# A change to a kernel

A Trainium2 kernel in raw Bass. Each change is traced through the code before it is run; then its result is given, and at the end why.

## The inputs

From the reference program:

~~~python
D_MODEL = 1024
BATCH = 1
SEQ = 256
DEPTH = 1
MEM_TOKENS = 256
EPS = 1e-6
MLA_HEADS = 8
MLA_NOPE = 64
MLA_ROPE = 32
MLA_V = 64
MLA_Q_RANK = 256
MLA_KV_RANK = 128
ROPE_BASE = 10000.0
Q_BLOCK = 128
HY_WIDTH = D_MODEL - MLA_HEADS * MLA_V
HY_ORDER = 2
HY_DIRS = 2
HY_BANDS = 16
HY_EMB = 1 + 2 * HY_BANDS
HY_FFN = 64
HY_TARGET = 1e-2
HY_FAST_PCT = 0.3
HY_SLOW_PCT = 1.5
OFF_Q = 0
OFF_KV = OFF_Q + MLA_Q_RANK
OFF_KR = OFF_KV + MLA_KV_RANK
OFF_HY = OFF_KR + MLA_ROPE
IN_COLS = OFF_HY + 3 * HY_WIDTH
MEM_HEADS = 4
MEM_HEAD_DIM = D_MODEL // MEM_HEADS
N_GROUPS = 4
EXPERTS_PER_GROUP = 8
TOP_K_IN_GROUP = 2
D_EXPERT = 256
D_MIX = D_MODEL
D_LRU = D_MIX // 2
D_ATTN = D_MIX - D_LRU
N_LRU_BLOCKS = 8
LRU_BLOCK = D_LRU // N_LRU_BLOCKS
CONV_WIDTH = 4
LRU_C = 8.0
N_HEADS = 8
HEAD_DIM = D_ATTN // N_HEADS
MOBA_BLOCK = 256
MOBA_TOPK = 3
Q_CHUNK = 32
REL_BUCKETS = 32
REL_MAX_DIST = 128
N_EXPERTS = N_GROUPS * EXPERTS_PER_GROUP
EXPERT_TOPK = 2
MOE_ROWS = 128
N_MOD = 6
def setup_inputs(seed=0):
    out = dict(first_inputs(seed))
    for name, value in second_inputs(seed + 1).items():
        if name != "x":
            out[name + "_2"] = value
    return out
def setup_inputs(seed=0):
    import zlib
    import numpy as np
    out = dict(_drawn_inputs(seed))
    spreads = {}
    factors = {'q_norm_g': 2.975,
     'hy_freq': 5.737,
     'attn_out_g': 3.166,
     'hy_out_g': 2.954,
     'cross_norm_g': 8.0,
     'mem_norm_g': 5.685,
     'ffn_norm_g': 3.702,
     'b_route_group': 7.656,
     'b_route_expert': 4.25,
     'final_norm_g': 20.798,
     'b_ada_2': 3.617,
     'conv_b_2': 8.0,
     'w_gate_a_2': 3.259,
     'b_gate_a_2': 64.0,
     'b_gate_x_2': 23.312,
     'rel_bias_2': 2.814,
     'norm_lru_g_2': 94.589,
     'norm_attn_g_2': 79.118,
     'ln1_b_2': 2.69,
     'b_router_group_2': 38.42,
     'b_router_expert_2': 60.756,
     'ln2_b_2': 2.76}
    for name, (base, spread) in spreads.items():
        noise = np.random.default_rng([zlib.crc32(name.encode()), seed]).standard_normal(out[name].shape)
        drawn = base * np.exp(spread * noise) if base else spread * noise
        out[name] = __import__('jax').numpy.asarray(drawn.astype(out[name].dtype))
    for name, factor in factors.items():
        out[name] = (out[name] * factor).astype(out[name].dtype)
    return out
~~~

## The kernel

This version passes the check below. Parts that the changes do not touch are left out, as marked.

~~~python
from contextlib import ExitStack
import concourse.bass as bass
import numpy as np
from concourse import mybir
F32 = mybir.dt.float32
F32R = mybir.dt.float32r
I32 = mybir.dt.int32
ALU = mybir.AluOpType
ACT = mybir.ActivationFunctionType
AXX = mybir.AxisListType.X
P = 128
S = 256
D = 1024
KD = D // P
TT = S // P
H1, NOPE, ROPE, VD = 8, 64, 32, 64
QR, KVR = 256, 128
LAT = QR + KVR + ROPE
HW = 512
ORDER = 2
EMB, FFN = 33, 64
XH, XHD = 4, 256
# ... lines 23 to 27 left out
SORTED = NPAIR + WIN
NX = NPAIR // WIN
RING = 4
SLOT = 3 * KD * FE
EPS1, EPS2 = 1e-6, 1e-5
ALPHA = float(2.0 ** 0.25)
LRU_C = 8.0
# ... lines 35 to 51 left out
NCOL = _n
# ... lines 53 to 58 left out
NTAB = _n
def _tables():
# ... lines 61 to 85 left out
    scale = (NOPE + ROPE) ** -0.5
# ... lines 87 to 102 left out
    filt = np.concatenate([split(sinm), split(cos0)], 1).astype(f)
# ... lines 104 to 107 left out
    feat = np.zeros((P, S), f)
    feat[:EMB] = z
# ... lines 110 to 114 left out
    onehot = np.zeros((P, 2 * S), f)
    onehot[bucket, np.arange(2 * S)] = 1
    return t, dft, filt, feat, onehot
UNITS = [("filt", 2048 + 2048 + 512 + 256 + 256 + 64 + 64), ("lat", KD * LAT), ("hy0", KD * HW), ("hy1", KD * HW), ("hy2", KD * HW),
# ... lines 119 to 121 left out
                           "ada8", "ada9")]
UNITS1 = len(UNITS)
UNITS2 = [(n, 4096) for n in ("win0", "ada10", "ada11", "win2", "win3", "win1", "win4", "wp0", "wp1")]
PLACE = {n: i for i, (n, _) in enumerate(UNITS)}
MOE_AT = [UNITS1, UNITS1 + NE + len(UNITS2)]
# ... lines 127 to 134 stand in the diff
    STAGES += ([(f"ada{_h}", 1)] if _h < 6 else []) + [(f"pT{_h}", 1)] \
        + ([(f"adac{_h}", 1)] if _h < 6 else []) + ([(f"sc{_h + 2}", 1)] if _h + 2 < H1 else []) + [(f"pv{_h}", 1)]
    if _h == 2:
        STAGES += [("cv0", 2)]
    if _h == 5:
        STAGES += [("zs1", 4)]
STAGES += [("cv1", 2), ("memT", 4), ("mk", 4), ("mv", 4), ("mixT", 4), ("wo", 4), ("cT", 4), ("mq", 4),
           ("xs0", 1), ("xs1", 1)]
for _h in range(XH):
    STAGES += ([(f"ada{6 + _h}", 1)] if _h < 2 else []) + [(f"xT{_h}", 1)] \
        + ([(f"adac{6 + _h}", 1)] if _h < 2 else []) + ([(f"xs{_h + 2}", 1)] if _h + 2 < XH else []) + [(f"xv{_h}", 1)]
STAGES += [("mo", 4)]
# ... lines 147 to 150 left out
STAGES += _moe_stages(1)
STAGES += [("ada10", 1), ("ada11", 1)]
# ... lines 153 to 191 left out
def two_blocks(nc, A, out):
    ctx = ExitStack()
    with ctx:
# ... lines 195 to 197 left out
        def sem(name):
            if name not in made:
                made[name] = ctx.enter_context(nc.semaphore(name))
            return made[name]
        tab = sb("tab", [P, NTAB])
        col = sb("col", [P, NCOL])
        X = sb("X", [P, TT, D])
# ... lines 205 to 210 left out
        mod = sb("mod", [P, 48])
        cm = sb("cm", [P, KD, 32])
        AR = 17408
        with ExitStack() as again:
            def twice(name, shape):
                return again.enter_context(nc.sbuf_tensor(name, shape, F32))
            ring = twice("ring", [P, RING, SLOT])
# ... lines 218 to 222 left out
        bank = [ctx.enter_context(nc.psum_tensor(f"bank{i}", [P, 512], F32)) for i in range(8)]
        bias_rows = nc.dram_tensor("bias_rows", (H1, 2 * S), F32, kind="Internal").ap()
        def three(ap, a):
            return ap.rearrange("p (a b) -> p a b", a=a)
        HT = three(HTf[:, :], KD)
        XN = three(XNf[:, :], TT)
        def T(name, rows=P):
            return tab[0:rows, TAB_AT[name]:TAB_AT[name] + dict(TABS)[name]]
        def C(name, k=0, w=1, rows=P):
            return col[0:rows, COL_AT[name] + k:COL_AT[name] + k + w]
# ... lines 233 to 236 left out
            assert used["st"] <= 352
            return st[:, used["st"] - n:used["st"]]
        def area(at, n):
            assert at + n <= AR
            return arena[:, at:at + n]
# ... lines 242 to 248 stand in the diff
        k_c0 = [area(6144 + 2560 * n, 512) for n in range(ORDER)]
        filt_f, filt_b = area(6656, 512), area(7168, 512)
        env = three(area(7680, 1024), 2)
        hytok = area(9216, 3072).rearrange("p (t w c) -> p t w c", t=TT, w=3)
        Z = hytok[:, :, 2, :]
# ... lines 254 to 257 left out
        arg, turn = area(13568, 256), area(13824, 256)
        lat = three(area(14336, TT * LAT), TT)
        latTb = three(area(15360, 1024), 4)
        h1, h2 = area(16384, 256), area(16640, 256)
# ... lines 262 to 268 left out
        low_x, low_m = three(XNf[:, :], KD), three(area(12288, 2048), KD)
        QX, oT = three(area(0, 2048), KD), three(area(2048, 2048), KD)
        xsT, ysT = three(area(0, KD * SORTED), KD), three(area(KD * SORTED, KD * SORTED), KD)
        at = 2 * KD * SORTED
# ... lines 273 to 302 left out
        def take(pe, stage, j=0):
            b, use = place(stage, j)
            assert use == taken[b], (stage, j, taken)
            taken[b] += 1
            if use:
                pe.wait_ge(sem(f"bank_free{b}"), use)
            return bank[b]
        def full(last, stage, j=0):
            last.then_inc(sem(f"bank_full{place(stage, j)[0]}"), 1)
        def got(eng, stage, j=0):
            b, use = place(stage, j)
            eng.wait_ge(sem(f"bank_full{b}"), use + 1)
            return bank[b]
# ... lines 316 to 320 left out
        def expert_banks(b):
            base = place(f"yTa{b}", 0)[0]
            at = [bank[(base + i) % 8] for i in range(6)]
            return at[4], at[5], at[0:2], at[2:4]
        def slot(i):
            return i % RING
        def arrived(eng, name):
            i = PLACE[name]
            eng.wait_ge(sem(f"slot_full{slot(i)}"), 16 * (i // RING + 1))
            return ring[:, slot(i), :]
        def vacated(sp, i):
# ... lines 332 to 334 left out
            for b, m in enumerate(MOE_AT):
                if m <= prev < m + NE:
                    sp.wait_ge(sem(f"down_done{b + 1}"), prev - m + 1)
# ... lines 338 to 341 left out
            sp.wait_ge(sem(f"bank_full{b}"), use + 1)
# ... lines 343 to 351 left out
        def high(act, name, chunks):
            arrived(act, name)
            for c in chunks:
                if c >= 2:
                    if name in ("wp0", "wp1") and c == 3:
                        got(act, f"wpa{name[2]}", 1)
                    else:
                        act.wait_ge(sem("w_used"), 2 * SPLIT.index(name) + c - 1 - (name == "wp1"))
                w, h = part_at(name, c)
                nc.scalar.activation(R(h), w, ACT.Copy).then_inc(sem("w_high"), 1)
        def low(dve, name, chunks):
            for c in chunks:
                dve.wait_ge(sem("w_high"), chunks_to(name, c))
                w, h = part_at(name, c)
                nc.vector.tensor_tensor(R(w), w, R(h), ALU.subtract).then_inc(sem("w_low"), 1)
        def ada_sum(i):
            return ring[:, slot(PLACE[f"ada{i}"]), 4096:4608]
        ssq_x, rstd_x = stat(2), stat(2)
# ... lines 370 to 384 left out
        sp_l, sp8 = stat(28), stat(4)
        sp8n = stat(4)
# ... lines 387 to 403 left out
        def _(sp):
            def load(i, src, width):
                vacated(sp, i)
                sp.dma_start(ring[:, slot(i), 0:width], src).then_inc(sem(f"slot_full{slot(i)}"), 16)
            def experts(b):
# ... lines 409 to 414 left out
                with sp.Fori(RING, NE - RING + 1, RING) as e0:
                    for r in range(RING):
                        s = slot(base + r)
                        src = w[bass.ds(e0 + r, 1)].rearrange("a p f -> p (a f)")
                        sp.wait_ge(sem(f"gu_done{b + 1}"), e0 + (r - RING + 1))
                        sp.dma_start(ring[:, s, 0:GU], src[:, 0:GU]).then_inc(sem(f"slot_full{s}"), 16)
                        sp.wait_ge(sem(f"down_done{b + 1}"), e0 + (r - RING + 1))
                        sp.dma_start(ring[:, s, GU:SLOT], src[:, GU:SLOT]).then_inc(sem(f"slot_down{r}"), 16)
                s = slot(base)
                sp.wait_ge(sem("routed"), b + 1)
                n = sp.value_load(tabi[0:1, 48:49], min_val=0, max_val=NX - 1)
                sp.wait_ge(sem(f"down_done{b + 1}"), NE - RING + 1)
                with sp.If(n > 0):
                    with sp.Fori(0, n) as j:
                        e = sp.value_load(tabi[0:1, bass.ds(40 + j, 1)], min_val=0, max_val=NE - 1)
                        sp.wait_ge(sem(f"extra_down{b + 1}"), j + 1)
                        sp.dma_start(ring[:, s, :], w[bass.ds(e, 1)].rearrange("a p f -> p (a f)")
# ... lines 432 to 445 stand in the diff
                                 ).then_inc(sem("skip"), 16)
            n = experts(0)
            for i, (name, width) in enumerate(UNITS2):
                if slot(MOE_AT[0] + NE + i) == slot(MOE_AT[0]) and i < RING:
                    sp.wait_ge(sem("extra_down1"), n + 1)
                load(MOE_AT[0] + NE + i, A[name], width)
            experts(1)
            sp.wait_ge(sem("stored"), 16 * TT)
        @block.tensor
        def _(pe):
            mm, tr = nc.tensor.matmul, nc.tensor.transpose
            def transposed(stage, src, n, ready_sem):
                ps = [take(pe, stage, j) for j in range(n // 2)]
# ... lines 459 to 465 left out
            def banks_of(stage):
                return [(stage, j) for j in range(4)]
# ... lines 468 to 475 left out
            def token_out(stage, units, x, x_low, src, banks=((0, 1), (2, 3)), between=lambda c: None):
                for name, js in zip(units, banks):
                    cols = dict(UNITS + UNITS2)[name] // KD
                    for c in range(CHUNKS):
                        if c == 0:
                            ps = [take(pe, stage, j) for j in js]
                        ready(pe, *src[c])
                        pe.wait_ge(sem("w_low"), chunks_to(name, c))
                        wl, wh = part_at(name, c)
                        for a in range(2):
                            k = 2 * c + a
                            for t in range(TT):
                                tok = slice(t * P, (t + 1) * P)
                                last = three_pass(ps[t][:, 0:cols], ((x[:, k, tok], x_low[:, k, tok]), (wh[:, a, :], wl[:, a, :])),
                                                  k == 0, k == KD - 1)
                                if k == KD - 1:
                                    full(last, stage, js[t])
                        if c < 2:
                            last.then_inc(sem("w_used"), 1)
                        between(c)
            def channel_out(stage, units, x, x_low, src):
                for u, name in enumerate(units):
                    ps = [take(pe, stage, 2 * u + i) for i in range(2)]
                    for c in range(CHUNKS):
                        channel_chunk(stage, u, name, c, ps, x, x_low, src)
            def channel_chunk(stage, u, name, c, ps, x, x_low, src):
# ... lines 502 to 504 left out
                for a in range(2):
                    k = 2 * c + a
                    for i in range(4):
# ... lines 508 to 511 left out
                        if k == KD - 1 and i % 2:
                            full(last, stage, 2 * u + i // 2)
                if c < 2:
                    last.then_inc(sem("w_used"), 1)
            fw = ring[:, slot(PLACE["filt"]), :]
            w3, sin_m, cos_0 = fw[:, 0:2048], three(fw[:, 4096:4608], TT), three(fw[:, 4608:4864], TT)
            feat, fw1, fw2 = fw[0:EMB, 4864:5120], fw[0:EMB, 5120:5184], fw[0:FFN, 5184:5248]
# ... lines 519 to 527 stand in the diff
                for t in range(TT):
                    ps = take(pe, f"hyT{third}", t)
                    for i in range(4):
                        last = tr(ps[:, i * P:(i + 1) * P], conv_t[:, i, t * P:(t + 1) * P], ident)
                    full(last, f"hyT{third}", t)
            def filters(n):
                pe.wait_ge(sem("sine"), 2)
                pe.wait_ge(sem("h2_one"), 1)
                for t in range(TT):
                    for d in range(2):
                        ps = take(pe, f"f3_{n}", 2 * t + d)
                        c = (2 * n + d) * HW
                        full(mm(ps[:, :], h2[0:FFN + 1, t * P:(t + 1) * P], w3[0:FFN + 1, c:c + HW],
# ... lines 541 to 548 stand in the diff
                    for t in range(TT):
                        last = mm(ps[:, :], m[:, t, :], src[:, t, :], start=t == 0, stop=t == TT - 1)
                    full(last, f"sp{n}", j)
            def z_spectrum(n):
                if n == 0:
# ... lines 554 to 557 left out
                for f in range(TT):
                    for j, m in ((2 * f, fwd_c), (2 * f + 1, fwd_s)):
                        ps = take(pe, f"zs{n}", j)
                        for t in range(TT):
                            last = mm(ps[:, :], m[:, t, f * P:(f + 1) * P], Z[:, t, :], start=t == 0, stop=t == TT - 1)
                        full(last, f"zs{n}", j)
            def convolve(n):
                pe.wait_ge(sem("product"), TT * (n + 1))
                for t in range(TT):
                    ps = take(pe, f"cv{n}", t)
                    for f in range(TT):
                        mm(ps[:, :], inv_c[:, f, t * P:(t + 1) * P], spec_r[:, f, :], start=f == 0, stop=False)
                        last = mm(ps[:, :], inv_s[:, f, t * P:(t + 1) * P], spec_i[:, f, :],
                                  start=False, stop=f == TT - 1)
                    full(last, f"cv{n}", t)
            def ada(i):
                w = three(arrived(pe, f"ada{i}")[:, 0:4096], KD)
                ps = take(pe, f"ada{i}")
                for k in range(KD):
                    g = 32 * (k % 4)
                    last = mm(ps[g:g + 32, :], cm[:, k, :], w[:, k, :], start=k < 4, stop=k >= 4)
                full(last, f"ada{i}")
            def ada_col(i):
                ready(pe, f"ada{i}")
                ps = take(pe, f"adac{i}")
# ... lines 583 to 597 stand in the diff
            for j, srcs in ((0, (lat[:, :, 0:P], lat[:, :, P:QR])), (1, (lat[:, :, QR:QR + KVR], krb))):
                ps = take(pe, "latT", j)
                for a, src in enumerate(srcs):
                    for t in range(TT):
                        last = tr(ps[:, a * S + t * P:a * S + (t + 1) * P], src[:, t, :], ident)
                full(last, "latT", j)
            channel_out("hy2", ["hy2"], HT, low_x, banks_of("hT"))
            hyena_tok(1)
            w = arrived(pe, "mla")
            wq, wk, wv = three(w[:, 0:2048], 2), w[:, 2048:2560], w[:, 2560:3072]
            for j in range(2):
                ready(pe, "latT", j)
            for j in range(4):
                ps = take(pe, "uq", j)
# ... lines 612 to 648 left out
            pe.wait_ge(sem("cm"), 1)
# ... lines 650 to 712 left out
            def moe(b):
# ... lines 714 to 786 left out
                def step(e, r, count, first=()):
# ... lines 788 to 792 left out
                    pe.wait_ge(sem(f"slot_full{slot(base + r)}"), count)
# ... lines 794 to 823 left out
                down(ring[:, slot(base + NE - 1), :]).then_inc(sem(f"down_done{b}"), 1)
# ... lines 825 to 1001 left out
        def _(act):
            A_ = nc.scalar.activation
            steps = [0]
            def link(ins):
                steps[0] += 1
                ins.then_inc(sem("act_step"), 1)
                act.wait_ge(sem("act_step"), steps[0])
# ... lines 1009 to 1018 left out
            def channel_evac(stage, dst, n, scale, bias=None, even=0):
                for j in range(even, n, 2):
                    ps = got(act, stage, j)
                    for a in range(2):
                        k = 2 * j + a
                        src = ps[:, a * S:(a + 1) * S]
                        if scale is None:
                            last = A_(dst[:, k, :], src, ACT.Copy)
                        elif bias is None:
                            last = A_(dst[:, k, :], src, ACT.Copy, scale=scale(k))
# ... lines 1029 to 1048 stand in the diff
                for j in range(2):
                    ps = got(act, f"hy{third}", j)
                    for a in range(2):
                        i = 4 * third + 2 * j + a
                        A_(conv_t[:, 2 * j + a, :], ps[:, a * S:(a + 1) * S], ACT.Identity,
                           scale=C("hy_conv_w", 12 + i), bias=C("hy_conv_b", i)).then_inc(sem("mid_tap"), 1)
            def decays(n):
                for t in range(TT):
                    for d in range(2):
                        i = 4 * n + 2 * t + d
                        if i >= 2:
                            act.wait_ge(sem("parts"), i - 1)
                        c = (2 * n + d) * HW
                        A_(env[:, i % 2, :], dec[:, c:c + HW], ACT.Exp, scale=T("negt")[:, t:t + 1]
                           ).then_inc(sem("env"), 1)
            def high_evac(stage, dst, n, scale, bias=None):
                for j in range(n):
                    ps = got(act, stage, j)
                    for a in range(2):
                        k = 2 * j + a
                        src = ps[:, a * S:(a + 1) * S]
                        if scale is None:
                            last = A_(R(dst[:, k, :]), src, ACT.Copy)
                        elif bias is None:
                            last = A_(R(dst[:, k, :]), src, ACT.Copy, scale=scale(k))
                        else:
                            last = A_(R(dst[:, k, :]), src, ACT.Identity, scale=scale(k), bias=bias(k))
                    last.then_inc(sem("x_high"), 1)
            def copies(stage, dsts):
                for j, dst in enumerate(dsts):
                    ps = got(act, stage, j)
                    free(A_(dst, ps[:, :], ACT.Copy), stage, j)
            def spectra(n):
                copies(f"sp{n}", [k_c[n][:, 0, :], k_c[n][:, 1, :], k_s[n][:, 0, :], k_s[n][:, 1, :], k_c0[n]])
# ... lines 1083 to 1105 stand in the diff
            hyena_conv(1)
            ps = got(act, "latT", 0)
            A_(latTb[:, 0, :], ps[:, 0:S], ACT.Copy, scale=C("q_norm_g", 0))
            free(A_(latTb[:, 1, :], ps[:, S:2 * S], ACT.Copy, scale=C("q_norm_g", 1)), "latT", 0)
            ps = got(act, "latT", 1)
            A_(latTb[:, 2, :], ps[:, 0:S], ACT.Copy, scale=C("kv_norm_g"))
            free(A_(latTb[:, 3, :], ps[:, S:2 * S], ACT.Copy), "latT", 1)
            high(act, "hy2", (2, 3))
            copies("hyT1", [hytok[:, t, 1, :] for t in range(TT)])
            hyena_conv(2)
# ... lines 1116 to 1132 left out
            act.dma_start(XN, A["mem"].rearrange("(t p) d -> p t d", p=P)).then_inc(sem("mem_in"), 16)
# ... lines 1134 to 1170 left out
            for h in range(XH):
# ... lines 1172 to 1175 left out
                for t in range(TT):
                    last = A_(prob[:, h % 2, t, :], ps[:, t * S:(t + 1) * S], ACT.Exp, bias=xmax[:, h, t:t + 1],
                              scale=float(XHD ** -0.5), accum_out=xsum[:, h, t:t + 1])
# ... lines 1179 to 1196 left out
            def moe(b):
# ... lines 1198 to 1204 left out
                for t in range(TT):
                    A_(R(xn_high[:, t, :]), XN[:, t, :], ACT.Copy).then_inc(sem("xn_high"), 1)
                act.wait_ge(sem("g_diff"), b)
                A_(gex, cand4, ACT.Exp).then_inc(sem("g_exp"), 1)
# ... lines 1209 to 1211 left out
                A_(ex2, m2, ACT.Exp).then_inc(sem("e_exp"), 1)
# ... lines 1213 to 1234 left out
                def silu(e):
                    act.wait_ge(sem(f"gsum{b}"), e + 1)
                    A_(sg, gu_sum[:, 0:2 * WIN], ACT.Silu).then_inc(sem(f"silu{b}"), 1)
# ... lines 1238 to 1262 left out
                with act.If(n > 0):
                    with act.Fori(0, n) as j:
# ... lines 1265 to 1267 left out
                        A_(sg, gu_sum[:, 0:2 * WIN], ACT.Silu).then_inc(sem(f"extra_s{b}"), 1)
# ... lines 1269 to 1272 left out
                for j in range(8):
                    ps = got(act, (f"yTa{b}", f"yTb{b}")[j // 4], j % 4)
                    A_(R(ytok[:, j // 2, (j % 2) * 512:(j % 2 + 1) * 512]), ps[:, :], ACT.Copy,
                       scale=pair_w[:, j // 2:j // 2 + 1]).then_inc(sem("x_high"), 1)
# ... lines 1277 to 1290 left out
            A_(dev_f, eps_f, ACT.Sqrt, scale=float(1 / (EPS2 * ALPHA ** 2))).then_inc(sem("dev"), 1)
# ... lines 1292 to 1295 left out
            act.wait_ge(sem("mod"), 1)
# ... lines 1297 to 1308 left out
            for j in range(2):
                ps = got(act, "xl", j)
                for a in range(2):
                    i = 2 * j + a
                    A_(xc[:, i, :], ps[:, a * S:(a + 1) * S], ACT.Identity, scale=C("conv_w_2", 12 + i),
                       bias=C("conv_b_2", i)).then_inc(sem("last_tap"), 1)
# ... lines 1315 to 1324 left out
            act.wait_ge(sem("lam"), 1)
# ... lines 1326 to 1334 left out
            A_(th[:, :, :], th[:, :, :], ACT.Sqrt).then_inc(sem("mult"), 1)
# ... lines 1336 to 1344 left out
            def attention_out(i):
# ... lines 1346 to 1349 left out
                A_(R(aoT[:, i, :]), ps[:, 0:S], ACT.Copy, scale=C("norm_attn_g_2", i)).then_inc(sem("x_high"), 1)
# ... lines 1351 to 1355 left out
            for h in range(H1):
# ... lines 1357 to 1366 left out
                if h == 3:
                    copies("g1r", [g1row[:, 0:512], g1row[:, 512:1024]])
                    act.wait_ge(sem("lru_out"), 1)
                    for i in range(4):
                        A_(R(loT[:, i, :]), hh[:, i, :], ACT.Copy, scale=C("norm_lru_g_2", i)).then_inc(sem("lo_g"), 1)
# ... lines 1372 to 1377 left out
                if h == 6:
                    high(act, "wp0", (3,))
                    act.wait_ge(sem("zeros"), 1)
# ... lines 1381 to 1396 left out
            A_(dev_n[2][:, 0:1], ssq_z, ACT.Sqrt, scale=1.0 / D, bias=eps_2).then_inc(sem("dev"), 1)
# ... lines 1398 to 1402 left out
        def _(dve):
            V = nc.vector
            steps = [0]
            def link(ins):
                steps[0] += 1
                ins.then_inc(sem("dve_step"), 1)
                dve.wait_ge(sem("dve_step"), steps[0])
# ... lines 1410 to 1413 left out
            def normalised(tag, src, dst, rstd, done):
                dve.wait_ge(sem("roots"), upto(ROOTS, tag))
                for t in range(TT):
                    V.tensor_scalar(dst(t), src(t), rstd[:, t:t + 1], None, ALU.mult).then_inc(sem("normed"), 1)
                norm_done(done)
# ... lines 1419 to 1439 left out
            def low_evac(stage, hi, dst, n, scale, bias=None, early=True):
                if not early:
                    got(dve, stage, n - 1)
                for j in (range(n) if isinstance(n, int) else n):
                    x_highs[0] += 1
                    ps = got(dve, stage, j)
                    dve.wait_ge(sem("x_high"), x_highs[0])
                    for a in range(2):
                        k = 2 * j + a
                        src = ps[:, a * S:(a + 1) * S]
                        if scale is None:
                            last = V.tensor_tensor(R(dst[:, k, :]), src, R(hi[:, k, :]), ALU.subtract)
                        elif bias is None:
                            last = V.scalar_tensor_tensor(out=R(dst[:, k, :]), in0=src, scalar=scale(k), in1=R(hi[:, k, :]),
                                                          op0=ALU.mult, op1=ALU.subtract)
                        else:
                            link(V.tensor_scalar(dst[:, k, :], src, scale(k), bias(k), ALU.mult, ALU.add))
                            last = V.tensor_tensor(R(dst[:, k, :]), dst[:, k, :], R(hi[:, k, :]), ALU.subtract)
                    free(last, stage, j)
            def sine_argument(stage, bias, freq):
                ps = got(dve, stage)
                y, n = arg[0:FFN, :], turn[0:FFN, :]
                free(V.tensor_scalar(y, ps[0:FFN, 0:S], C(bias, 0, 1, FFN), freq, ALU.add, ALU.mult), stage)
                ready(dve, stage)
                link(V.tensor_scalar(n, y, float(1 / TWO_PI), MAGIC, ALU.mult, ALU.add))
                link(V.tensor_scalar(n, n, MAGIC, None, ALU.subtract))
# ... lines 1466 to 1494 stand in the diff
                    free(V.tensor_copy(lat[:, t, :], ps[:, 0:LAT]), "lat", t)
                    ready(dve, "lat", t)
                dve.wait_ge(sem("zeros"), 1)
                kr, kc, ks = lat[:, :, QR + KVR:LAT], three(T("kcos"), TT), three(T("ksin"), TT)
                hf = ROPE // 2
                link(V.tensor_tensor(krb[:, :, 64:96], kr, kc, ALU.mult))
                link(V.tensor_tensor(krb[:, :, 96:96 + hf], kr[:, :, hf:ROPE], ks[:, :, 0:hf], ALU.mult))
                link(V.tensor_tensor(krb[:, :, 96 + hf:128], kr[:, :, 0:hf], ks[:, :, hf:ROPE], ALU.mult))
                link(V.tensor_tensor(krb[:, :, 64:96], krb[:, :, 64:96], krb[:, :, 96:128], ALU.add))
                V.tensor_copy(krb[:, :, 96:128], krb[:, :, 64:96]).then_inc(sem("lat_n"), 1)
            def modulation(i):
                ps = got(dve, f"adac{i}")
                m = mod[:, 4 * i:4 * i + 4]
                free(V.tensor_tensor(m, ps[:, 0:4], C("b_ada_2", 4 * i, 4), ALU.add), f"adac{i}")
            def outer_taps(third):
                for j in range(2):
                    ps = got(dve, f"hy{third}", j)
                    for a in range(2):
                        i = 4 * third + 2 * j + a
                        u, c = ps[:, a * S:(a + 1) * S], conv_t[:, 2 * j + a, :]
                        dve.wait_ge(sem("mid_tap"), 4 * third + 2 * j + 2)
                        link(V.scalar_tensor_tensor(out=c[:, 1:S], in0=u[:, 0:S - 1], scalar=C("hy_conv_w", i),
                                                    in1=c[:, 1:S], op0=ALU.mult, op1=ALU.add))
                        last = V.scalar_tensor_tensor(out=c[:, 0:S - 1], in0=u[:, 1:S], scalar=C("hy_conv_w", 24 + i),
                                                      in1=c[:, 0:S - 1], op0=ALU.mult, op1=ALU.add)
# ... lines 1520 to 1527 stand in the diff
                    dve.wait_ge(sem("env"), i + 1)
                    ps = got(dve, f"f3_{n}", 2 * t)
                    free(V.tensor_tensor(filt_f, ps[:, :], env[:, 0, :], ALU.mult), f"f3_{n}", 2 * t)
                    ps = got(dve, f"f3_{n}", 2 * t + 1)
                    dve.wait_ge(sem("env"), i + 2)
                    free(V.scalar_tensor_tensor(out=filt_b, in0=ps[:, :], scalar=T("tmask")[:, t:t + 1],
# ... lines 1534 to 1551 stand in the diff
                V.tensor_scalar(lat[:, t, 0:QR], lat[:, t, 0:QR], rstd_l[:, t:t + 1], None, ALU.mult)
                last = V.tensor_scalar(lat[:, t, QR:QR + KVR], lat[:, t, QR:QR + KVR], rstd_l[:, 2 + t:3 + t],
                                       None, ALU.mult)
                last.then_inc(sem("lat_n"), 1)
            low(dve, "hy2", (0, 1))
            outer_taps(1)
            low(dve, "hy2", (2, 3))
            outer_taps(2)
            qtab = T("qtab").unsqueeze(1).broadcast_to([P, 2, S])
# ... lines 1561 to 1563 left out
            ready(dve, "latT", 1)
# ... lines 1565 to 1685 left out
            def moe(b):
# ... lines 1687 to 1698 left out
                dve.wait_ge(sem("zeros"), 3)
# ... lines 1700 to 1718 left out
                V.tensor_tensor(m2, i2, m1, ALU.subtract).then_inc(sem("e_diff"), 1)
# ... lines 1720 to 1742 left out
                for t in range(TT):
                    link(V.tensor_scalar(R(sel[:, t, :]), iota, pos1[:, t:t + 1], None, ALU.is_equal))
                    V.scalar_tensor_tensor(out=R(sel[:, t, :]), in0=iota, scalar=pos2[:, t:t + 1], in1=R(sel[:, t, :]),
                                           op0=ALU.is_equal, op1=ALU.add).then_inc(sem(f"sel{b}"), 1)
# ... lines 1747 to 1752 left out
                if b == 1:
# ... lines 1754 to 1756 left out
                    V.tensor_scalar(mod[:, 32:40], mod[:, 32:40], 1.0, None, ALU.add).then_inc(sem("mod"), 1)
                if b == 2:
                    V.tensor_tensor(diag2, ident.unsqueeze(1).broadcast_to([P, KD, P]),
                                    mod[:, 40:48].unsqueeze(2).broadcast_to([P, KD, P]), ALU.mult).then_inc(sem("diag2"), 1)
# ... lines 1761 to 1892 left out
            def gained(j):
# ... lines 1894 to 1897 left out
                V.tensor_tensor(X[:, j // 2, cols], ps[:, :], ROW[:, cols], ALU.mult).then_inc(sem("f_gain"), 1)
# ... lines 1899 to 1907 left out
            def block2_start(t):
                dve.wait_ge(sem("dev"), t + 1)
                link(V.reciprocal(rstd_n[0][:, t:t + 1], dev_u[:, t:t + 1]))
                V.tensor_scalar(XN[:, t, :], X[:, t, :], mv_[0][:, t, 0:1], rstd_n[0][:, t:t + 1],
                                ALU.subtract, ALU.mult).then_inc(sem("normed"), 1)
# ... lines 1913 to 1970 left out
            dve.wait_ge(sem("mult"), 1)
# ... lines 1972 to 2090 left out
            V.tensor_scalar(XN[:, 0, :], X[:, 0, :], mean_z, rstd_n[2][:, 0:1], ALU.add, ALU.mult).then_inc(sem("normed"), 1)
# ... lines 2092 to 2094 left out
            V.tensor_scalar(XN[:, 1, :], X[:, 1, :], mv_[2][:, 1, 0:1], rstd_n[2][:, 1:2],
                            ALU.subtract, ALU.mult).then_inc(sem("normed"), 1)
# ... lines 2097 to 2126 left out
        def _(pool):
            G_ = nc.gpsimd
            steps = [0]
            def link(ins):
                steps[0] += 1
                ins.then_inc(sem("pool_step"), 1)
                pool.wait_ge(sem("pool_step"), steps[0])
# ... lines 2134 to 2138 left out
            def root(waits, sums, out_, width, eps, done):
# ... lines 2140 to 2149 left out
            G_.memset(h2[64:65, :], 1.0).then_inc(sem("h2_one"), 1)
            pool.wait_ge(sem("h2_one"), 1)
            for n, m in enumerate((krb[:, :, :], cm[:, :, :], zero32)):
                G_.memset(m, 0.0).then_inc(sem("zeros"), 1)
                pool.wait_ge(sem("zeros"), n + 1)
            pool.dma_start(wr[:, 0, :], A["wr"]).then_inc(sem("wr"), 16)
# ... lines 2156 to 2161 left out
            pool.dma_start(wr[:, 1, :], A["wr_2"]).then_inc(sem("wr"), 16)
# ... lines 2163 to 2182 left out
            pool.dma_start(oneh, A["onehot"]).then_inc(sem("onehot"), 16)
            pool.dma_start(relb[0:BUCKETS, :], A["rel_bias_2"]).then_inc(sem("onehot"), 16)
# ... lines 2185 to 2187 left out
            pool.dma_start(ROW[:, 0:1024], A["gates_w"]).then_inc(sem("gates_w"), 16)
# ... lines 2189 to 2203 left out
            for t in range(TT):
                pool.wait_ge(sem("x_end"), t + 1)
                pool.dma_start(out[t * P:(t + 1) * P, :], X[:, t, :]).then_inc(sem("stored"), 16)
# ... lines 2207 to 2222 left out
def _arrays(i):
    t, dft, filt, feat, onehot = _tables()
# ... lines 2225 to 2237 left out
    a["lat"] = _ktiles(w_in[:, :LAT])
# ... lines 2239 to 2281 left out
~~~

## The check

Each version is built for the chip and then run in the instruction-level simulator with its race detector on. The run must end, and the outputs must be finite and agree with the reference within bounds. A version can fail by a data race, a semaphore race, a deadlock, NaN or inf, wrong values, a read of memory that it has not written, or a refusal by the build. The simulator fills memory that was never written with NaN and refuses most reads of bytes that still belong to an earlier tile.

## Change 1, to the kernel above

~~~diff
--- before.py
+++ after.py
@@ -127,8 +127,8 @@
 PLACE.update({n: UNITS1 + NE + i for i, (n, _) in enumerate(UNITS2)})
 GU = 2 * KD * FE
 FEAT = S + 2 * FFN
-STAGES = [("f1", 1), ("f2", 1), ("f3_0", 4), ("hT", 4), ("sp0", 5), ("f3_1", 4), ("lat", 2), ("sp1", 5),
-          ("hy0", 2), ("hy1", 2), ("hyT0", 2), ("latT", 2), ("hy2", 2), ("hyT1", 2),
+STAGES = [("f1", 1), ("hT", 4), ("lat", 2), ("f2", 1), ("f3_0", 4), ("f3_1", 4), ("hy0", 2), ("sp0", 5), ("sp1", 5),
+          ("hy1", 2), ("hyT0", 2), ("latT", 2), ("hy2", 2), ("hyT1", 2),
           ("uq", 4), ("uk", 4), ("uv", 2), ("hyT2", 2), ("zs0", 4)]
 STAGES += [("sc0", 1), ("sc1", 1)]
 for _h in range(H1):
@@ -242,7 +242,8 @@
         dft = area(0, 2048)
         fwd_c, fwd_s = three(dft[:, 0:512], TT), three(dft[:, 512:1024], TT)
         inv_c, inv_s = three(dft[:, 1024:1536], TT), three(dft[:, 1536:2048], TT)
-        even, odd = three(area(2048, 1024), TT), three(area(3072, 1024), TT)
+        even = [three(area(a, 1024), TT) for a in (2048, 9216)]
+        odd = [three(area(a, 1024), TT) for a in (3072, 10240)]
         spec_r, spec_i = three(area(2048, 1024), TT), three(area(3072, 1024), TT)
         k_c = [three(area(4096 + 2560 * n, 1024), TT) for n in range(ORDER)]
         k_s = [three(area(5120 + 2560 * n, 1024), TT) for n in range(ORDER)]
@@ -432,14 +433,17 @@
                                      ).then_inc(sem(f"extra_w{b + 1}"), 16)
                 return n
             at = dict(UNITS)["filt"] - FEAT
-            sp.dma_start(ring[:, slot(0), at:at + FEAT], A["filt"][:, at:at + FEAT]).then_inc(sem("feat"), 16)
-            sp.dma_start(col[:, :], A["col"]).then_inc(sem("tab"), 16)
-            sp.dma_start(tab[:, :], A["tab"]).then_inc(sem("tab"), 16)
-            sp.dma_start(ring[:, slot(0), 0:at], A["filt"][:, 0:at]).then_inc(sem(f"slot_full{slot(0)}"), 16)
             for t in range(TT):
                 sp.dma_start(X[:, t, :], A["x"][t * P:(t + 1) * P, :]).then_inc(sem(f"x_in{t}"), 16)
+            sp.dma_start(tab[:, 0:P], A["tab"][:, 0:P]).then_inc(sem("tab"), 16)
+            sp.dma_start(col[:, :], A["col"]).then_inc(sem("tab"), 16)
+            sp.dma_start(ring[:, slot(0), at:at + FEAT], A["filt"][:, at:at + FEAT]).then_inc(sem("feat"), 16)
+            load(PLACE["lat"], A["lat"], dict(UNITS)["lat"])
+            sp.wait_ge(sem("tab"), 32)
+            sp.dma_start(tab[:, P:NTAB], A["tab"][:, P:NTAB]).then_inc(sem("tab"), 16)
+            sp.dma_start(ring[:, slot(0), 0:at], A["filt"][:, 0:at]).then_inc(sem(f"slot_full{slot(0)}"), 16)
             sp.dma_start(dft, A["dft"]).then_inc(sem("dft"), 16)
-            for i, (name, width) in list(enumerate(UNITS))[1:]:
+            for i, (name, width) in list(enumerate(UNITS))[2:]:
                 load(i, A[name], width)
                 if name == "hy0":
                     sp.dma_start(ROW[:, 1024:2048], bass.AP(A["hy_skip"].tensor, 0, [[0, P], [1, ORDER * HW]])
@@ -519,9 +523,11 @@
             pe.wait_ge(sem("feat"), 16)
             ps = take(pe, "f1")
             full(mm(ps[0:FFN, 0:S], fw1, feat, start=True, stop=True), "f1")
-            pe.wait_ge(sem("sine"), 1)
-            ps = take(pe, "f2")
-            full(mm(ps[0:FFN, 0:S], fw2, h1[0:FFN, :], start=True, stop=True), "f2")
+            def second_layer(c):
+                if c == 1:
+                    pe.wait_ge(sem("sine"), 1)
+                    ps = take(pe, "f2")
+                    full(mm(ps[0:FFN, 0:S], fw2, h1[0:FFN, :], start=True, stop=True), "f2")
             def hyena_tok(third):
                 for j in range(2):
                     ready(pe, f"hy{third}", j)
@@ -541,8 +547,8 @@
                                 start=True, stop=True), f"f3_{n}", 2 * t + d)
             def filter_spectra(n):
                 pe.wait_ge(sem("parts"), 2 * TT * (n + 1))
-                cases = [(fwd_c[:, :, 0:P], even), (fwd_c[:, :, P:S], even), (sin_m[:, :, 0:P], odd),
-                         (sin_m[:, :, P:S], odd), (cos_0, even)]
+                cases = [(fwd_c[:, :, 0:P], even[n]), (fwd_c[:, :, P:S], even[n]), (sin_m[:, :, 0:P], odd[n]),
+                         (sin_m[:, :, P:S], odd[n]), (cos_0, even[n])]
                 pe.wait_ge(sem("dft"), 16)
                 for j, (m, src) in enumerate(cases):
                     ps = take(pe, f"sp{n}", j)
@@ -583,15 +589,16 @@
                 for c in range(4):
                     last = mm(ps[:, c:c + 1], ada_sum(i)[:, c * P:(c + 1) * P], ones[:, 0:1], start=True, stop=True)
                 full(last, f"adac{i}")
-            arrived(pe, "filt")
-            filters(0)
             pe.wait_ge(sem("tab"), 32)
             transposed("hT", XN, KD, "xn_x")
+            token_out("lat", ["lat"], HT, low_x, banks_of("hT"), between=second_layer)
+            arrived(pe, "filt")
+            pe.wait_ge(sem("tab"), 48)
+            filters(0)
+            filters(1)
+            channel_out("hy0", ["hy0"], HT, low_x, banks_of("hT"))
             filter_spectra(0)
-            filters(1)
-            token_out("lat", ["lat"], HT, low_x, banks_of("hT"))
             filter_spectra(1)
-            channel_out("hy0", ["hy0"], HT, low_x, banks_of("hT"))
             channel_out("hy1", ["hy1"], HT, low_x, banks_of("hT"))
             hyena_tok(0)
             pe.wait_ge(sem("lat_n"), 3)
@@ -1029,20 +1036,9 @@
                         else:
                             last = A_(dst[:, k, :], src, ACT.Identity, scale=scale(k), bias=bias(k))
                     free(last, stage, j)
-            act.wait_ge(sem("tab"), 32)
-            A_(mod[:, 0:8], C("c_2", 0, 8), ACT.Silu).then_inc(sem("silu_c"), 1)
             lam = C("lru_lambda_2", 0, 4)
             spa, spy = sp_l[:, 0:4], sp_l[:, 4:8]
-            link(A_(spa, lam, ACT.Abs))
-            A_(spy, spa, ACT.Exp, scale=-1.0).then_inc(sem("lam_exp"), 1)
-            act.wait_ge(sem("lam_one"), 1)
-            A_(sp_l[:, 12:16], sp_l[:, 8:12], ACT.Ln).then_inc(sem("lam_ln"), 1)
-            act.wait_ge(sem("arg"), 1)
-            A_(h1[0:FFN, :], arg[0:FFN, :], ACT.Sin).then_inc(sem("sine"), 1)
-            act.wait_ge(sem("arg"), 2)
-            A_(h2[0:FFN, :], arg[0:FFN, :], ACT.Sin).then_inc(sem("sine"), 1)
-            dec = arrived(act, "filt")[:, 2048:4096]
-            link(A_(dec, dec, ACT.Abs))
+            dec = ring[:, slot(PLACE["filt"]), 2048:4096]
             def hyena_conv(third):
                 if third:
                     got(act, f"hyT{third - 1}", 1)
@@ -1083,23 +1079,36 @@
             def ada_evac(i):
                 ps = got(act, f"ada{i}")
                 free(A_(ada_sum(i), ps[:, :], ACT.Copy), f"ada{i}")
-            decays(0)
             squares("x", lambda t: X[:, t, :], lambda t: XN[:, t, :], ssq_x,
                     lambda t: act.wait_ge(sem(f"x_in{t}"), 16))
+            act.wait_ge(sem("tab"), 32)
             high_evac("hT", HT, 4, lambda k: C("mix_norm_g", k))
             high(act, "lat", (0, 1))
-            spectra(0)
+            act.wait_ge(sem("arg"), 1)
+            A_(h1[0:FFN, :], arg[0:FFN, :], ACT.Sin).then_inc(sem("sine"), 1)
+            high(act, "lat", (2, 3))
+            arrived(act, "filt")
+            link(A_(dec, dec, ACT.Abs))
+            act.wait_ge(sem("arg"), 2)
+            A_(h2[0:FFN, :], arg[0:FFN, :], ACT.Sin).then_inc(sem("sine"), 1)
+            act.wait_ge(sem("tab"), 48)
+            decays(0)
+            high(act, "hy0", (0, 1))
             decays(1)
-            high(act, "lat", (2, 3))
+            link(A_(spa, lam, ACT.Abs))
+            A_(spy, spa, ACT.Exp, scale=-1.0).then_inc(sem("lam_exp"), 1)
             for t in range(TT):
                 ready(act, "lat", t)
                 square(latTb[:, 0, :], lat[:, t, 0:QR], ssq_l[:, t:t + 1])
                 square(latTb[:, 1, 0:KVR], lat[:, t, QR:QR + KVR], ssq_l[:, 2 + t:3 + t])
-            high(act, "hy0", (0, 1))
+            high(act, "hy0", (2, 3))
+            hyena_conv(0)
+            high(act, "hy1", (0, 1))
+            spectra(0)
+            A_(mod[:, 0:8], C("c_2", 0, 8), ACT.Silu).then_inc(sem("silu_c"), 1)
+            act.wait_ge(sem("lam_one"), 1)
+            A_(sp_l[:, 12:16], sp_l[:, 8:12], ACT.Ln).then_inc(sem("lam_ln"), 1)
             spectra(1)
-            high(act, "hy0", (2, 3))
-            high(act, "hy1", (0, 1))
-            hyena_conv(0)
             high(act, "hy1", (2, 3))
             copies("hyT0", [hytok[:, t, 0, :] for t in range(TT)])
             high(act, "hy2", (0, 1))
@@ -1466,29 +1475,21 @@
                 link(V.scalar_tensor_tensor(out=y, in0=n, scalar=-PI_HI, in1=y, op0=ALU.mult, op1=ALU.add))
                 link(V.scalar_tensor_tensor(out=y, in0=n, scalar=-PI_LO, in1=y, op0=ALU.mult, op1=ALU.add))
                 V.tensor_scalar(y, y, PI_IN, -PI_IN, ALU.min, ALU.max).then_inc(sem("arg"), 1)
-            dve.wait_ge(sem("tab"), 32)
-            sine_argument("f1", "hy_b1", C("hy_freq", 0, 1, FFN))
-            dve.wait_ge(sem("lam_exp"), 1)
             spy, one_y, ln_y, den, is0, ratio = [sp_l[:, 4 * i:4 * i + 4] for i in range(1, 7)]
-            V.tensor_scalar(one_y, spy, 1.0, None, ALU.add).then_inc(sem("lam_one"), 1)
-            dve.wait_ge(sem("silu_c"), 1)
-            dve.wait_ge(sem("zeros"), 2)
-            V.tensor_copy(cm[:, :, 0:1], mod[:, 0:8].unsqueeze(2)).then_inc(sem("cm"), 1)
-            dve.wait_ge(sem("cm"), 1)
-            sine_argument("f2", "hy_b2", C("hy_freq", 1, 1, FFN))
-            dve.wait_ge(sem("lam_one"), 1)
-            link(V.tensor_scalar(den, one_y, 1.0, None, ALU.subtract))
-            link(V.tensor_scalar(is0, den, 0.0, None, ALU.is_equal))
-            link(V.tensor_tensor(den, den, is0, ALU.add))
-            link(V.reciprocal(ratio, den))
-            dve.wait_ge(sem("lam_ln"), 1)
-            link(V.tensor_tensor(den, ln_y, is0, ALU.add))
-            link(V.tensor_tensor(ratio, ratio, den, ALU.mult))
-            link(V.tensor_tensor(ratio, ratio, spy, ALU.mult))
-            link(V.tensor_scalar(den, C("lru_lambda_2", 0, 4), -1.0, 0.0, ALU.mult, ALU.max))
-            link(V.tensor_tensor(ratio, ratio, den, ALU.add))
-            link(V.tensor_scalar(sp8, ratio, LRU_C, None, ALU.mult))
-            V.tensor_scalar(sp8n, ratio, -LRU_C, None, ALU.mult).then_inc(sem("lam"), 1)
+            def lru_scale():
+                dve.wait_ge(sem("lam_one"), 1)
+                link(V.tensor_scalar(den, one_y, 1.0, None, ALU.subtract))
+                link(V.tensor_scalar(is0, den, 0.0, None, ALU.is_equal))
+                link(V.tensor_tensor(den, den, is0, ALU.add))
+                link(V.reciprocal(ratio, den))
+                dve.wait_ge(sem("lam_ln"), 1)
+                link(V.tensor_tensor(den, ln_y, is0, ALU.add))
+                link(V.tensor_tensor(ratio, ratio, den, ALU.mult))
+                link(V.tensor_tensor(ratio, ratio, spy, ALU.mult))
+                link(V.tensor_scalar(den, C("lru_lambda_2", 0, 4), -1.0, 0.0, ALU.mult, ALU.max))
+                link(V.tensor_tensor(ratio, ratio, den, ALU.add))
+                link(V.tensor_scalar(sp8, ratio, LRU_C, None, ALU.mult))
+                V.tensor_scalar(sp8n, ratio, -LRU_C, None, ALU.mult).then_inc(sem("lam"), 1)
             def latents():
                 for t in range(TT):
                     ps = got(dve, "lat", t)
@@ -1520,8 +1521,6 @@
                     free(last, f"hy{third}", j)
             def filter_parts(n):
                 for t in range(TT):
-                    if n:
-                        got(dve, "sp0", 4)
                     i = 4 * n + 2 * t
                     if i:
                         dve.wait_ge(sem("parts"), i)
@@ -1534,18 +1533,28 @@
                                                 in1=env[:, 1, :], op0=ALU.mult, op1=ALU.mult), f"f3_{n}", 2 * t + 1)
                     ready(dve, f"f3_{n}", 2 * t)
                     ready(dve, f"f3_{n}", 2 * t + 1)
-                    V.tensor_tensor(even[:, t, :], filt_f, filt_b, ALU.add).then_inc(sem("parts"), 1)
-                    V.tensor_tensor(odd[:, t, :], filt_f, filt_b, ALU.subtract).then_inc(sem("parts"), 1)
+                    V.tensor_tensor(even[n][:, t, :], filt_f, filt_b, ALU.add).then_inc(sem("parts"), 1)
+                    V.tensor_tensor(odd[n][:, t, :], filt_f, filt_b, ALU.subtract).then_inc(sem("parts"), 1)
+            normalised("x", lambda t: X[:, t, :], lambda t: XN[:, t, :], rstd_x, "xn_x")
+            dve.wait_ge(sem("tab"), 32)
+            sine_argument("f1", "hy_b1", C("hy_freq", 0, 1, FFN))
+            low_evac("hT", HT, low_x, 4, lambda k: C("mix_norm_g", k), early=False)
+            low(dve, "lat", (0, 1, 2, 3))
+            sine_argument("f2", "hy_b2", C("hy_freq", 1, 1, FFN))
+            low(dve, "hy0", (0, 1))
+            dve.wait_ge(sem("tab"), 48)
             filter_parts(0)
-            normalised("x", lambda t: X[:, t, :], lambda t: XN[:, t, :], rstd_x, "xn_x")
-            low_evac("hT", HT, low_x, 4, lambda k: C("mix_norm_g", k), early=False)
-            low(dve, "lat", (0, 1))
+            latents()
+            low(dve, "hy0", (2, 3))
             filter_parts(1)
-            low(dve, "lat", (2, 3))
-            latents()
-            low(dve, "hy0", (0, 1, 2, 3))
+            outer_taps(0)
             low(dve, "hy1", (0, 1))
-            outer_taps(0)
+            dve.wait_ge(sem("lam_exp"), 1)
+            V.tensor_scalar(one_y, spy, 1.0, None, ALU.add).then_inc(sem("lam_one"), 1)
+            dve.wait_ge(sem("silu_c"), 1)
+            dve.wait_ge(sem("zeros"), 2)
+            V.tensor_copy(cm[:, :, 0:1], mod[:, 0:8].unsqueeze(2)).then_inc(sem("cm"), 1)
+            lru_scale()
             low(dve, "hy1", (2, 3))
             dve.wait_ge(sem("roots"), upto(ROOTS, "lkv"))
             for t in range(TT):
~~~

### Trace

1. Hunks in order.
 - STAGES: bank order becomes f1, hT, lat, f2, f3_0, f3_1, hy0, sp0, sp1, hy1 and so on.
 - Arena: `even` and `odd` become lists; copy 1 sits at 9216 and 10240.
 - SP queue: X first, then `tab[:, 0:P]`, `col`, feat, unit lat, a wait for tab 32, the rest of tab, filt, dft. `tab` now ends at 48, and the load loop starts at unit 2.
 - PE f2: becomes the callback `second_layer`.
 - PE `filter_spectra`: uses `even[n]`, `odd[n]`.
 - PE main order: hT, lat (with f2 inside), filters 0 and 1, hy0, spectra 0 and 1.
 - ACT preamble removed: silu_c, the lam steps, both sines and the Abs of dec move down.
 - ACT main order rewritten around `decays`, `high`, `spectra`.
 - DVE preamble: f1 and f2 arguments, `one_y` and cm move; the lambda chain becomes `lru_scale`.
 - DVE `filter_parts`: loses `got(dve, "sp0", 4)`; writes `even[n]`, `odd[n]`.
 - DVE main order rewritten.

2. STAGES against PE takes. If `place` deals the 8 banks out cyclically (its lines are left out), f1=0, hT=1..4, lat=5,6, f2=7, f3_0=0..3, f3_1=4..7, hy0=0,1, sp0=2..6, sp1=7,0..3, hy1=4,5. PE takes f1, hT, lat at c == 0, f2 at `between(1)`, f3_0, f3_1, hy0, sp0, sp1, hy1. The order agrees with the list, and the total of 28 uses before hy1 is the same as before, so `assert use == taken[b]` holds.

3. Arena. `even[1]` is 9216..10240 and `odd[1]` is 10240..11264, both inside `hytok` (9216..12288). Could a hytok write meet the PE read of them? ACT writes hytok in `copies("hyT0", ...)`, which follows `spectra(1)`, whose `got` on sp1 j=4 means that PE finished reading both. `k_c[1]` at 6656..7680 covers `filt_f` and `filt_b`, and `k_s[1]` at 7680..8704 covers `env`; both are written in `spectra(1)`, after `pe.wait_ge(sem("parts"), 8)` let sp1 run. These close. Lines 254 to 257, with other areas, are left out.

4. The `tab` semaphore. The first two DMAs bring it to 32, and `sp.wait_ge(sem("tab"), 32)` holds the third back, so no wait for 32 can be met by the third. The Trainium skill's DMA page says only the full count means the data has landed, and 32 is the full count of the two. `negt`, `tmask` and `kcos` are read after waits for 48. That `ident` is the first 128 columns of tab rests on left-out lines.

5. f2 inside lat. After chunk 1 PE waits sine 1. ACT gives it after `high(act, "lat", (0, 1))` and arg 1. DVE gives arg 1 from f1 after `normalised`, before `low_evac`; nothing in that chain needs lat chunk 2. ACT `high` of chunks 2 and 3 waits w_used 1 and 2, and both are incremented before `between(1)` runs. DVE `low` of lat 0 to 3 therefore ends, PE issues f2 after chunk 1, and DVE gets f2 for arg 2. This part advances.

6. ACT from there: `arrived(act, "filt")`, Abs, wait arg 2, h2 sine (sine reaches 2), tab 48, `decays(0)`, `high(act, "hy0", (0, 1))`, `decays(1)`, the lam steps, lat squares, `high(act, "hy0", (2, 3))`.
 DVE from there: `sine_argument("f2", ...)`, `low(dve, "hy0", (0, 1))`, tab 48, `filter_parts(0)`, `latents()`, `low(dve, "hy0", (2, 3))`, `filter_parts(1)`.

7. Does `decays(0)` end on its own? `i = 4 * n + 2 * t + d` and `if i >= 2: act.wait_ge(sem("parts"), i - 1)`. Trips for n=0:
 - t=0, d=0: i=0, no wait, writes `env[:, 0, :]`, env=1.
 - t=0, d=1: i=1, no wait, writes `env[:, 1, :]`, env=2.
 - t=1, d=0: i=2, waits parts >= 1, because env half 0 is to be reused.
 - t=1, d=1: i=3, waits parts >= 2.
 So it needs the first trip of `filter_parts(0)`, where the printed increments of parts stand: `.then_inc(sem("parts"), 1)` on the even and odd writes. Nothing before that on DVE increments parts.

8. Does DVE reach `filter_parts(0)` while ACT waits at i=2? The instruction before it is `low(dve, "hy0", (0, 1))`, which begins with `dve.wait_ge(sem("w_high"), chunks_to("hy0", 0))`. The body of `chunks_to` is left out, but it counts the high chunks up to and including this one, since the next lines read `h` of that chunk. With lat's four chunks in front, if hy0 follows lat in SPLIT, this is 5. ACT has then incremented w_high four times, all for lat. The fifth comes from `high(act, "hy0", (0, 1))`, which ACT issues after `decays(0)`.

9. The cycle: ACT at `decays(0)` i=2 waits parts >= 1, held by DVE; DVE at `low` of hy0 chunk 0 waits for the high half of hy0, held by ACT. Each engine's stream waits in order, so neither can go past its wait. Could PE or SP break it? PE can run filters(0) into banks 0 to 3, and then waits for lat's banks in f3_1, freed only by `latents()`, which is also after the stuck point. SP only loads. Neither increments parts or w_high in printed lines. Before the change, ACT ran `decays(0)` while DVE had nothing of hy0 in front of `filter_parts(0)`, so the cycle is new.

10. A second cycle of the same kind follows. For n=1, i=6 waits parts >= 5, which is the even write of `filter_parts(1)` at t=0. DVE puts `low(dve, "hy0", (2, 3))` before it, and ACT puts `high(act, "hy0", (2, 3))` after `decays(1)`. It would stop the run even if the first were gone.

11. Remaining places, briefly. Dropping `got(dve, "sp0", 4)` is covered by the second even/odd copy. `lam_exp`, `lam_one`, `silu_c` and `lam_ln` are given and awaited in matching order: ACT gives lam_exp and silu_c before it waits lam_one, and DVE gives lam_one before it waits silu_c.

12. Weighing: the bank order, arena copies and tab split hold on the printed lines. The first fault met is the wait cycle between ACT and DVE in steps 7 to 9. It depends on no timing, so it is certain on every schedule, and no wrong value or race is visible before it. The forecast is a hang.

Verdict before the run: it deadlocks (chance of passing: 3 in 100).

### Result

The version deadlocked.

~~~text
DeadlockException: Deadlock detected!
simulate(): machine quiescent with 31 timeline(s) still parked — deadlock:
  core 0 I-4133: parked on SemWait { wait: SyncWait { sync_type: semaphore, id: 145, ant_name: Some("parts"), wait_mode: sem_ge_imm, wait_value: Some(1), wait_reg: None }, receive_overhead_ns: 8 }
  core 0 I-477: parked on SemWait { wait: SyncWait { sync_type: semaphore, id: 142, ant_name: Some("bank_free5"), wait_mode: sem_ge_imm, wait_value: Some(1), wait_reg: None }, receive_overhead_ns: 29 }
[cut]
~~~

## Trying a fix

Steps 8 and 9 found it: I-4133, parked on `parts` at 1, is likely ACT's third `decays(0)` trip, and `bank_free5` at 1 likely PE's `f3_1` take. The message is cut. Each DVE `low` of `hy0` must follow its `filter_parts`; step 10's cycle needs this too.

~~~diff
--- before.py
+++ after.py
@@ -1542,10 +1542,10 @@
             low(dve, "lat", (0, 1, 2, 3))
             sine_argument("f2", "hy_b2", C("hy_freq", 1, 1, FFN))
-            low(dve, "hy0", (0, 1))
             dve.wait_ge(sem("tab"), 48)
             filter_parts(0)
+            low(dve, "hy0", (0, 1))
             latents()
+            filter_parts(1)
             low(dve, "hy0", (2, 3))
-            filter_parts(1)
             outer_taps(0)
             low(dve, "hy1", (0, 1))
~~~

`filter_parts(0)` and `filter_parts(1)` now run against `decays(0)` and `decays(1)` with no `hy0` high half in front that ACT still owes. `latents()` frees lat's banks before `filter_parts(1)`, and PE reaches `hy0` once `filters(1)` is issued. The order of `w_high` and `w_low` counts is unchanged. The remaining risk is in left-out lines: the layout of `tab`, arena areas under the second `even` and `odd`, and `vacated`. A pass is likelier than not. Chance of passing: 82 in 100.

The patched version passed the check.

The pass confirms that the order of the two streams was the fault. The patch cures it, giving up only the change's placing of each `low` of `hy0` ahead of its filter work. "Each DVE `low` of `hy0` must follow its `filter_parts`" is too strong: by the code, ACT's `high` of each pair could instead precede its `decays`. No run tested the ACT move alone, and the patched version was not run on a chip.

## Why change 1 failed

The rule is that an in-order stream holds everything behind a wait, so two engines that feed each other both ways need each output placed before the wait that depends on it. It comes from the order of the printed streams. Before the change the same `parts` waits stood, but `filter_parts(0)` preceded every `low`, and `filter_parts(1)` preceded the one `low` of `hy0`, which took all four chunks. The hang page of the Trainium skill lists unsatisfiable semaphore waits as a cause of hangs, so a chip would hang as well; not run.

The trace in hindsight. The forecast was right, and steps 7 to 9 decided it. Step 8 calls the `low` of `hy0` the instruction before `filter_parts(0)`, but the wait for `tab` at 48 stands between them, as step 6 lists; DVE stops at the `low`, so the cycle is the same. Step 9 also foresaw PE stopping at f3_1. Step 10's second cycle is real in the failing order but was not reached; the patched version does not have it. Step 2's cyclic bank deal and step 8's reading of `chunks_to` and SPLIT rested on left-out lines; the printed bank wait supports the first, and the second still lacks its printed DVE wait. Step 4's place of `ident` in `tab` also rested on left-out lines; the patched version retains that split and passed.

To carry over. When work is reordered on two engines that wait for each other both ways, list both streams with each wait's producer, and check that a two-half buffer's reuse wait (here i >= 2) does not stand before the output its consumer's stream needs first.
